# A change to a kernel

A Trainium2 kernel in raw Bass. Each change is traced through the code before it is run; then its result is given, and at the end why.

## The inputs

From the reference program:

~~~python
D_MODEL = 1024
BATCH = 1
SEQ = 2048
DEPTH = 1
DEC_BATCH = 8
DEC_SEQ = 8
PAST_LEN = 8192
PAGE_SIZE = 128
HEAD_DIM = 64
H_A = 8
Q_LORA = 384
KV_LORA = 256
QK_NOPE = 64
QK_ROPE = 32
V_HEAD = 64
H_B = 4
DILATED_PATTERNS = ((128, 1), (512, 4), (2048, 16))
WIN_MAX = 2048
ROT_DIM = HEAD_DIM // 4
H_C = 4
N_MEM = 256
MIX_A = H_A * V_HEAD
MIX_B = H_B * HEAD_DIM
MIX_C = H_C * HEAD_DIM
MIX_WIDTH = MIX_A + MIX_B + MIX_C
ROPE_THETA = 500000.0
EPS = 1e-6
Q_BLOCK = 128
ATT_SCALE = HEAD_DIM ** -0.5
MLA_SCALE = (QK_NOPE + QK_ROPE) ** -0.5
PROJ_SIZES = (Q_LORA, KV_LORA, QK_ROPE, MIX_B, MIX_B, MIX_B, MIX_C, MIX_WIDTH)
D_PROJ = sum(PROJ_SIZES)
SPLIT_POINTS = tuple(int(c) for c in np.cumsum(PROJ_SIZES)[:-1])
kernel_name = 'hymba_mla_dilated_memxattn_decode_step'
_drawn_inputs = setup_inputs
def setup_inputs(seed: int = 0) -> dict:
    key = jax.random.key(seed)
    ks = jax.random.split(key, 21)
    n_pages = PAST_LEN // PAGE_SIZE
    n_used = DEC_BATCH * n_pages
    n_pool = n_used + n_used // 4
    buf_len = min(WIN_MAX, PAST_LEN)
    def normal(k, shape, scale=1.0):
        return jax.random.normal(k, shape, jnp.float32) * scale
    def gain(k, n):
        return 1.0 + normal(k, (DEPTH, n), 0.01)
    page_table = jax.random.permutation(ks[5], n_pool)[:n_used].reshape(DEC_BATCH, n_pages).astype(jnp.int32)
    return {
        'x_prompt': normal(ks[0], (BATCH, SEQ, D_MODEL)),
        'x_sample': normal(ks[1], (DEC_BATCH, DEC_SEQ, D_MODEL)),
        'mem_prompt': normal(ks[2], (BATCH, N_MEM, D_MODEL)),
        'cache_ckv': normal(ks[3], (DEPTH, n_pool, PAGE_SIZE, KV_LORA)),
        'cache_krope': normal(ks[4], (DEPTH, n_pool, PAGE_SIZE, QK_ROPE)),
        'page_table': page_table,
        'cache_win_k': normal(ks[6], (DEPTH, DEC_BATCH, buf_len, H_B, HEAD_DIM)),
        'cache_win_v': normal(ks[7], (DEPTH, DEC_BATCH, buf_len, H_B, HEAD_DIM)),
        'cache_mem_k': normal(ks[8], (DEPTH, DEC_BATCH, N_MEM, H_C, HEAD_DIM)),
        'cache_mem_v': normal(ks[9], (DEPTH, DEC_BATCH, N_MEM, H_C, HEAD_DIM)),
        'norm_in': gain(ks[10], D_MODEL),
        'w_in': normal(ks[11], (DEPTH, D_MODEL, D_PROJ), D_MODEL ** -0.5),
        'q_a_norm': gain(ks[12], Q_LORA),
        'w_uq': normal(ks[13], (DEPTH, Q_LORA, H_A, QK_NOPE + QK_ROPE), Q_LORA ** -0.5),
        'kv_a_norm': gain(ks[14], KV_LORA),
        'w_uk': normal(ks[15], (DEPTH, KV_LORA, H_A, QK_NOPE), KV_LORA ** -0.5),
        'w_uv': normal(ks[16], (DEPTH, KV_LORA, H_A, V_HEAD), KV_LORA ** -0.5),
        'mem_norm': gain(ks[17], D_MODEL),
        'w_mem_kv': normal(ks[18], (DEPTH, D_MODEL, 2 * MIX_C), D_MODEL ** -0.5),
        'w_out': normal(ks[19], (DEPTH, MIX_WIDTH, D_MODEL), MIX_WIDTH ** -0.5),
        'norm_final': 1.0 + normal(ks[20], (D_MODEL,), 0.01),
    }
def setup_inputs(seed=0):
    import zlib
    import numpy as np
    out = dict(_drawn_inputs(seed))
    spreads = {}
    factors = {'cache_ckv': 7.248,
     'cache_krope': 8.0,
     'norm_in': 5.728,
     'q_a_norm': 8.0,
     'kv_a_norm': 5.792,
     'mem_norm': 5.769,
     'norm_final': 5.872}
    for name, (base, spread) in spreads.items():
        noise = np.random.default_rng([zlib.crc32(name.encode()), seed]).standard_normal(out[name].shape)
        drawn = base * np.exp(spread * noise) if base else spread * noise
        out[name] = jnp.asarray(drawn.astype(out[name].dtype))
    for name, factor in factors.items():
        out[name] = (out[name] * factor).astype(out[name].dtype)
    return out
~~~

## The kernel

This version passes the check below. Parts that the changes do not touch are left out, as marked.

~~~python
from collections import namedtuple
from contextlib import ExitStack
import math
import numpy as np
import concourse.bass as bass
from concourse import mybir
F32 = mybir.dt.float32
F32R = mybir.dt.float32r
I32 = mybir.dt.int32
ALU = mybir.AluOpType
ACT = mybir.ActivationFunctionType
AXX = mybir.AxisListType.X
AXY = mybir.AxisListType.XY
P = 128
D = 1024
DK = D // P
SEQ = 2048
NT_PROMPT = SEQ // P
DEC_B, DEC_T = 8, 8
NS = DEC_B * DEC_T
NT = NT_PROMPT + 1
TOK = NT * P
H_A, NOPE, ROPE, VH = 8, 64, 32, 64
QL, KVL = 384, 256
# ... lines 25 to 35 left out
UNIT = 32
# ... lines 37 to 44 left out
FEATURES = FB_KR * P + ROPE
# ... lines 46 to 53 left out
class Buffers:
# ... lines 55 to 63 left out
    def pad(self, name, size=UNIT):
        self.stack.enter_context(self.nc.sbuf_tensor(f"{self.prefix}_pad_{name}", [P, size // 4], F32, side=self.side))
    def ps(self, name, shape):
        return self.stack.enter_context(self.nc.psum_tensor(f"{self.prefix}_{name}", shape, F32))
    def sem(self, name):
        self.sems.append(self.nc.alloc_semaphore(f"{self.prefix}_{name}"))
        return self.sems[-1]
# ... lines 71 to 79 left out
def input_projection(nc, io, in_rms, mkT, mv, x_raw, ident, zero, owner, kept):
    RAW = 3
    with ExitStack() as stack:
# ... lines 83 to 91 left out
        rows = b.sb("rows", [P, 2, D])
# ... lines 93 to 111 left out
        RING = len(w_from)
# ... lines 113 to 126 left out
        x_loaded = [b.sem(f"x_loaded{i}") for i in range(2)]
        rot_loaded = [b.sem(f"rot_loaded{i}") for i in range(2)]
        rows_loaded = [b.sem(f"rows_loaded{i}") for i in range(2)]
        rows_used, x_high, x_low = b.sem("rows_used"), b.sem("x_high"), b.sem("x_low")
# ... lines 131 to 149 left out
            def load_x(n, u):
                sp.wait_ge(x_low, n + 1)
                sp.dma_start(x_raw[:, u, :, :], io["xT"].rearrange("(k p) t -> p k t", p=P)[:, :, bass.ds(n * P, P)]).then_inc(x_loaded[u], 16)
# ... lines 153 to 446 left out
class Host:
    CH, CW = 512, 256
# ... lines 449 to 453 left out
        self.page = self.buf[:, 0:SEQ]
# ... lines 455 to 463 left out
class LatentWeights:
    CH = 512
# ... lines 466 to 488 left out
def prompt_windows_and_memory(nc, io, mkT, mv, x_raw, projected, ahead, host, owner):
# ... lines 490 to 521 left out
    with ExitStack() as stack:
# ... lines 523 to 615 left out
        def gpsimd(pool):
# ... lines 617 to 620 left out
            def split_ahead(step):
# ... lines 622 to 639 left out
                elif step < 6 + 2 * ahead.QK:
                    k, low = divmod(step - 6, 2)
                    for gs, ns in ahead.QPARTS:
                        raw, by = ahead.wq_raw[:, :, k, ns], "p g (h n) -> p (g h) n"
                        high, rest = (part[:, k, gs, :].rearrange(by, n=ns.stop - ns.start) for part in (ahead.wq_hi, ahead.wq_lo))
# ... lines 645 to 670 left out
        def tensor(pe, product):
            def score(g):
# ... lines 673 to 685 left out
                for h in range(H_B):
                    rows = slice(HD * (h % 2), HD * (h % 2) + HD)
                    if seg == "mem":
                        x, at = (x_early, w) if w < DK else (x_late, w - DK)
                        mine, keys = x[rows, h // 2, at * P:(at + 1) * P], mkT[rows, h // 2, :]
                    elif seg == "d1":
                        mine, keys = qT[rows, h // 2, w * P:(w + 1) * P], kT[rows, h // 2, (w - n + 1) * P:(w + 1) * P]
                    else:
                        s = staged_at[g] % 2
                        mine, keys = q_tile[rows, s, h // 2, :], k_tile[rows, s, h // 2, (2 - n) * P:]
# ... lines 696 to 748 left out
        def scalar(act):
            def exponentials(g):
                n, u = blocks_of(g), g % 2
                low, total = stats(g)
# ... lines 753 to 773 left out
        def vector(dve):
            def keep_scores(g):
                seg, w = SLOTS[g]
                n, u = blocks_of(g), g % 2
                low, _ = stats(g)
# ... lines 779 to 826 left out
        rows = H_A * DEC_T
# ... lines 828 to 841 left out
class PromptState:
    CH = 512
# ... lines 844 to 852 left out
        cols = slice(c * self.CH, (c + 1) * self.CH)
# ... lines 854 to 857 left out
        cols = slice(c * self.CH, (c + 1) * self.CH)
        sp.dma_start(io["mla_qn"].rearrange("(g p) t -> p g t", p=P)[:, :, cols], self.q_nope[:]).then_inc(self.qn_stored, 16)
def prompt_latent_projections(nc, io, prompt, sample, ahead, host, owner):
    CH = 512
# ... lines 862 to 873 left out
    with ExitStack() as stack:
# ... lines 875 to 1040 left out
        def tensor(pe):
            def side_step(what, k):
# ... lines 1043 to 1057 left out
                elif what == "score":
                    pe.wait_ge(latent_kept, 2)
                    pe.wait_ge(q_rotated, 4)
                    for s in range(DEC_B):
                        mine = slice(s * DEC_T, (s + 1) * DEC_T)
# ... lines 1063 to 1143 left out
        def vector(dve, first):
# ... lines 1145 to 1181 left out
            def shares():
# ... lines 1183 to 1240 left out
def prompt_latent_attention(nc, io, prompt, sample, host, owner):
    QB = 2
    CW = QB * P
    CH = 512
    NI = SEQ // CW
    UNITS = [(m, i) for m in range(H_A // 2) for i in (range(NI) if m % 2 == 0 else reversed(range(NI)))]
# ... lines 1247 to 1253 left out
    STEPS_OF_SCORES = [(u, j, c) for u, (m, i) in enumerate(UNITS) for j in range(QB) for c in range(chunks(i, j))]
    SCORES = [(u, j, c, s) for u, j, c in STEPS_OF_SCORES for s in range(2)]
    PAIRS = [i + 1 for m, i in UNITS]
# ... lines 1257 to 1267 left out
    SCORED_AHEAD = 2
    def scored_by(t):
        for u in range(NU):
            end = slots_of[u] - SCORED_AHEAD
# ... lines 1272 to 1276 left out
    def order():
# ... lines 1278 to 1285 left out
        for n in range(len(GROUPS) + 1):
            turns = [(u, p) for u, both in GROUPS[n:n + 1] for p in both]
            values = [(u, p) for u, both in GROUPS[n - 1:n] for p in both] if n else []
            end = min(scored_by(2 * n + 2), len(STEPS_OF_SCORES))
# ... lines 1290 to 1312 left out
    with ExitStack() as stack:
# ... lines 1314 to 1331 left out
        RING = len(turned_into)
# ... lines 1333 to 1338 left out
        LOWS = NR // 2
# ... lines 1340 to 1491 left out
        def tensor(pe):
            def score(k):
# ... lines 1494 to 1505 left out
                mine, cols = slice(j * P, (j + 1) * P), slice(c * CH, c * CH + n)
                nh, nl, rh, rl = (part[:, u % QBUF, mine] for part in (qn_hi, qn_lo, qr_hi, qr_lo))
                kh, kl, kr = k_hi[m % 2][:, cols], k_lo[m % 2][:, cols], kr_parts[:, cols]
                parts = ((nh, kh), (rh, kr), (nh, kl), (nl, kh), (rl, kr))
# ... lines 1510 to 1573 left out
        def kept_lanes(u, p, lane):
            g, r = pair_at[u, p], ring_at["turn", u, p]
            dst = turned_into[g % RING].rearrange("p b (j l) -> p (b j) l", l=P)[:, :, 64 * lane:64 * lane + 64]
            return dst, turned[:, r % 2, lane, :].rearrange("p (m l) -> p m l", l=64)
        def scalar(act):
# ... lines 1579 to 1586 left out
            def keep_turned(u, p):
# ... lines 1588 to 1595 left out
                dst, src = kept_lanes(u, p, 0)
# ... lines 1597 to 1620 left out
        def vector(dve):
            def keep_scores(n):
# ... lines 1623 to 1630 left out
                low = bias[:, at:at + 1] if chunks(i, j) == 1 else lowest[:, at % LOWS, c:c + 1]
# ... lines 1632 to 1636 left out
            def keep_turned(u, p):
# ... lines 1638 to 1645 left out
                dst, src = kept_lanes(u, p, 1)
# ... lines 1647 to 1695 left out
        self.raw = [p[:, k, :] for p in self.pairs for k in range(2)]
        spare = host.page
        self.x = spare[:, 0:D].rearrange("p (k t) -> p k t", t=P)
        self.junk, self.y, self.rows = spare[:, D:], self.raw[0], self.pairs[1]
        self.blocks, self.mixed = self.raw[4], self.raw[5].rearrange("p (b c j t) -> p b c j t", b=4, c=2, t=UNIT)
        self.mix = host.buf[:, SEQ:SEQ + D]
# ... lines 1702 to 1707 left out
        self.x_loaded, self.w_low = b.sem("x_loaded"), b.sem("w_low")
        self.x_high, self.x_low, self.gained, self.w_high, self.mix_stored = (b.sem(n) for n in ("x_high", "x_low", "gained", "w_high", "mix_stored"))
def sample_attention(nc, io, sample, late, host, ahead, stack, memory, owner):
# ... lines 1711 to 1716 left out
    W = H_B * DEC_T
# ... lines 1718 to 1726 left out
    LAST = DEC_B - 1
# ... lines 1728 to 1748 left out
    low, den, share = (b.sb(n, [P, DEC_B]) for n in ("low", "den", "share"))
# ... lines 1750 to 1787 left out
        b.sem(n) for n in ("k_turned", "scores_done", "max_done", "biased", "exp_done", "shrunk", "p_done", "pT_kept", "pv_done", "acc_done"))
    win_turned, win_kept_act, win_kept_dve, win_scored, win_max, win_biased, win_exp_done, win_p_done, win_pT_kept, win_valued, win_acc = (
        b.sem(n) for n in ("win_turned", "win_kept_act", "win_kept_dve", "win_scored", "win_max", "win_biased", "win_exp_done", "win_p_done",
                           "win_pT_kept", "win_valued", "win_acc"))
    fin_link, fin_exp, swapped, merged, extra_read, last_swapped, last_merged, lat_kept, out_done, out_kept = (
        b.sem(n) for n in ("fin_link", "fin_exp", "swapped", "merged", "extra_read", "last_swapped", "last_merged", "lat_kept", "out_done", "out_kept"))
    win_k_loaded, win_v_loaded = b.sem("win_k_loaded"), b.sem("win_v_loaded")
    win_consts, ways_set, ways_loaded, ways_link, ways_log, q_zero, q_made = (
        b.sem(n) for n in ("win_consts", "ways_set", "ways_loaded", "ways_link", "ways_log", "q_zero", "q_made"))
    win_moved, win_link, win_exp, win_act, mem_scaled, win_dve, win_stored = (
        b.sem(n) for n in ("win_moved", "win_link", "win_exp", "win_act", "mem_scaled", "win_dve", "win_stored"))
# ... lines 1799 to 1817 left out
    def sync(sp, output):
        feat = io["featT"].rearrange("(f p) t -> p f t", p=P)
        def load_rows(dst, name, s, loaded):
            sparse = io[name][s, 0:SPARSE * 256, :].rearrange("(g k s) c -> s k g c", k=16, s=16)
            for t in range(DEC_T):
                sp.dma_start(dst[16 * t:16 * t + 16, 0:SPARSE, :], sparse[t]).then_inc(loaded, 16)
            dense = io[name][s, SPARSE * 256:, :].rearrange("(g p) c -> p g c", p=P)
            sp.dma_start(dst[:, SPARSE:, :], dense).then_inc(loaded, 16)
# ... lines 1826 to 1839 left out
        for dst, f in ((qbT, FB_QB), (kbT, FB_KB), (qcT, FB_QC)):
# ... lines 1841 to 1843 left out
        for dst, name in ((ways, "win_mult"), (ways_mask, "win_mask")):
# ... lines 1845 to 1879 left out
    def gpsimd(pool):
# ... lines 1881 to 1905 left out
        mix = io["mix"][new, :].rearrange("(b t) c -> t b c", t=DEC_T)
# ... lines 1907 to 2198 left out
    def vector(dve, output):
# ... lines 2200 to 2310 left out
        def combine(s):
            mine = acc_win[0:W, 0, s, 0:KVL]
# ... lines 2313 to 2367 left out
        past_falls(slice(LAST, DEC_B), extra_stats, 1)
        for k in range(TAIL[3], TAIL[4]):
            output.first_low(dve, k)
        past_shares(slice(LAST, DEC_B), extra_stats, 1)
# ... lines 2372 to 2374 left out
        for c in range(2):
            keep_latent(c, [LAST], 1).then_inc(lat_kept, 1)
# ... lines 2377 to 2379 left out
        dve.tensor_copy(late.sample_mix, outs[0:NS, :]).then_inc(out_kept, 1)
# ... lines 2381 to 2383 left out
def output_projection(nc, io, in_rms, late, host, samples, stack, owner):
    b = Buffers(nc, stack, "fin", owner=owner)
    fresh = b.sb("combined", [P, 4, 2, 4, 512], F32R)
    wg_hi, wg_lo = (b.sb(n, [P, DK - 1, D], F32R) for n in ("wg_hi", "wg_lo"))
    gain, ident = late.gain, host.ident
    f_gain = b.sb("f_gain", [P, D])
    pats = b.sb("pats", [P, 2, 256])
    x_hi = b.sb("x_hi", [P, DK, P], F32R)
    x_lo = b.sb("x_lo", [P, DK, P], F32R)
    gated = b.sb("gated", [P, D])[:]
    block_rows = [b.sb(f"blocks{i}", [P, D])[:] for i in range(2)]
# ... lines 2395 to 2401 stand in the diff
    NEW_AT = ORDER.index(LAST)
    PAIRS = NT_PROMPT // 2
    HALVES = [slice(0, D // 2), slice(D // 2, D)]
    gate = b.ps("gate", [P, 2, 2, 512])
    prod = b.ps("prod", [P, 4, 512])
    ring = [gate[:, i // 2, i % 2, :] for i in range(4)] + [prod[:, i, :] for i in range(4)]
    bank_of = lambda p, i: ring[(7 * p + i) % 8]
    tokens_of = [(late.x_hi[:], late.x_lo[:]), (x_hi[:], x_lo[:])]
    quarter = [late.ckv[:, i, :, :].rearrange("p m c -> p (m c)") for i in range(4)]
    Q11, Q12, Q21, Q22 = range(4)
    by_k = lambda ap: ap.rearrange("p (j n) -> p j n", j=4)
    two = lambda ap: ap.rearrange("p r n -> p (r n)").rearrange("p (j n) -> p j n", j=4)
    B11, B21, B22, T3, T1, T2, T4 = range(7)
    w_parts = [(fresh[:, i, 0, :, :], fresh[:, i, 1, :, :]) for i in range(4)] + [
        (two(wg_hi[:, 0:2, :]), two(wg_hi[:, 2:4, :])),
        (two(wg_hi[:, 4:6, :]), two(wg_lo[:, 0:2, :])),
        (two(wg_lo[:, 2:4, :]), two(wg_lo[:, 4:6, :]))]
    W_FROM = {B11: Q11, B21: Q21, B22: Q22, T3: Q12, T1: Q11, T2: Q22, T4: Q21}
    W_ORDER = [B11, B21, B22, T3, T2, T1, T4]
    PRODUCTS = [B11, T3, T2, T1, B21, T4, B22]
    READS, ADDS = 7, 4
    in_half = lambda ap: [ap.rearrange("p (h j t) -> p h j t", h=2, t=P)[:, h, :, :] for h in range(2)]
# ... lines 2424 to 2444 stand in the diff
    quarter_loaded = late.gate_loaded
    QUARTERS = [32 + 64, 16 + 64, 16 + 64, 16 + 64]
# ... lines 2447 to 2462 stand in the diff
        return (wg_hi[:, k - 1, cols], wg_lo[:, k - 1, cols]) if k else (late.wg_hi[:, cols], late.wg_lo[:, cols])
    def by_token_block(part, blocks=4):
# ... lines 2465 to 2494 stand in the diff
            c, d = divmod(i, 2)
            if i == 0:
                sp.wait_ge(late.w_low, 1)
            sp.wait_ge(w_low, 2 * i + 1)
            src = io["w_out"].rearrange("(q c j f) n -> c q f j n", q=4, c=2, f=UNIT)[c]
            for q in range(4):
# ... lines 2501 to 2573 stand in the diff
            pool.tensor_tensor(mix[:, OWN], mix[:, OWN], pats[:, 0, :], ALU.add).then_inc(pats_added, 1)
# ... lines 2575 to 2587 stand in the diff
            pool.tensor_tensor(sums[S2], sums[S1], a1, ALU.subtract).then_inc(sums_made, 1)
# ... lines 2589 to 2596 stand in the diff
                    pool.wait_ge(bank_read, READS * p + reads)
                pool.tensor_tensor(mine[:, i, cols], mine[:, i, cols], term, ALU.add).then_inc(rows_added, 1)
        merge(0)
        samples.store_heads(pool)
        for t in range(1, NT):
            if t != NEW_AT:
# ... lines 2603 to 2611 stand in the diff
            act.wait_ge(combined, {T3: 2, T1: 1, T2: 3, T4: 4}[c])
        elif c == T3:
            act.wait_ge(combined, 2)
        else:
            act.wait_ge(quarter_loaded[W_FROM[c]], QUARTERS[W_FROM[c]])
        act.activation(w_parts[c][0], by_k(quarter[W_FROM[c]]), ACT.Copy).then_inc(part_high, 1)
    def split_low(dve, c):
        dve.wait_ge(part_high, w_at[c])
        high, low = w_parts[c]
# ... lines 2621 to 2630 stand in the diff
                act.wait_ge(blocks_turned, t)
                act.activation(gated[:, HALVES[c]], gate[:, t % 2, c, :], ACT.Silu, scale=in_rms[:, ORDER[t]:ORDER[t] + 1]).then_inc(silu_done, 1)
# ... lines 2633 to 2646 stand in the diff
            for i, src in enumerate((new_raw[:, :, 0, :], new_raw[:, :, 1, :], new_sum)):
                if i == 2:
                    act.wait_ge(new_summed, 1)
                act.activation(by_token_block(new_parts[i], 2), by_feature_block(src), ACT.Copy).then_inc(new_high, 1)
        def fold_new(c):
            act.wait_ge(new_done, c + 1)
            act.wait_ge(gated_done, NT)
            if c:
                act.wait_ge(new_whole, 2 * c)
            act.activation(fold, prod[LOW, 2 + c, :], ACT.Copy).then_inc(new_folded, 1)
        def square(j, src, lanes=slice(0, P), col=None):
            col = j if col is None else col
            if col:
                act.wait_ge(squared, col)
            act.activation(junk[lanes, 0:src.shape[-1]], src, ACT.Square, accum_out=ss[lanes, col:col + 1]).then_inc(squared, 1)
# ... lines 2662 to 2664 left out
        def keep_first(p):
            act.wait_ge(prod_done, 7 * p + 1)
            if p:
                act.wait_ge(rows_added, ADDS * p)
            act.activation(first_kept, bank_of(p, 0), ACT.Copy).then_inc(kept_first, 1)
        split_x(1)
# ... lines 2671 to 2679 stand in the diff
                split_high(act, early[t])
        operand(0, 0)
        operand(0, 1)
        split_high(act, T2)
# ... lines 2684 to 2698 stand in the diff
            last = p + 1 == PAIRS
            if not last:
                for i in range(3):
# ... lines 2702 to 2721 stand in the diff
    def vector(dve):
# ... lines 2723 to 2729 stand in the diff
            if t != NEW_AT:
                dve.wait_ge(pats_added, 2 * merged_before(t) + 2)
            dve.tensor_tensor(gated, gated, mix[:], ALU.mult).then_inc(gated_done, 1)
            dve.wait_ge(gated_done, t + 1)
            if t >= 2:
                dve.wait_ge(blocks_stored[t % 2], stored_until(t - 2))
            dve.transpose(block_rows[t % 2], gated).then_inc(blocks_turned, 1)
        def combine(dst, plus, minus, *waits):
            for i in waits:
                dve.wait_ge(quarter_loaded[i], QUARTERS[i])
            dve.tensor_tensor(quarter[dst], quarter[plus], quarter[minus], ALU.subtract).then_inc(combined, 1)
# ... lines 2741 to 2747 stand in the diff
        def new_operands():
            for i, src in enumerate((new_raw[:, :, 0, :], new_raw[:, :, 1, :], new_sum)):
                dve.wait_ge(new_high, i + 1)
                part = new_parts[i]
                dve.tensor_tensor(part[:, :, LOW].rearrange("p j (b t) -> p b j t", t=UNIT), by_feature_block(src),
                                  by_token_block(part, 2).bitcast(F32), ALU.subtract).then_inc(new_low, 1)
        def add_new(c):
            mine = new_rows[NEW, HALVES[c]]
            if c == 0:
                dve.wait_ge(new_rows_loaded, 16)
            dve.wait_ge(new_done, c + 1)
            dve.tensor_tensor(mine, mine, prod[NEW, 2 + c, :], ALU.add).then_inc(new_whole, 1)
            dve.wait_ge(new_folded, c + 1)
            dve.wait_ge(new_whole, 2 * c + 1)
            dve.tensor_tensor(mine, mine, fold, ALU.add).then_inc(new_whole, 1)
        def means(j, squares, lanes=slice(0, P)):
            dve.wait_ge(squared, squares)
            dve.tensor_scalar(v[lanes, j:j + 1], ss[lanes, j:j + 1], 1.0 / D, EPS, ALU.mult, ALU.add).then_inc(meansq, 1)
        def scale(j, mine, lanes=slice(0, P), parts=(slice(0, D),)):
            dve.wait_ge(root, j + 1)
            dve.reciprocal(r[lanes, j:j + 1], sq[lanes, j:j + 1]).then_inc(inverted, 1)
            dve.wait_ge(inverted, j + 1)
            for cols in parts:
                dve.scalar_tensor_tensor(mine[:, cols], mine[:, cols], r[lanes, j:j + 1], f_gain[lanes, cols], ALU.mult, ALU.mult).then_inc(normed, 1)
        def middle_sums(p):
            dve.wait_ge(kept_first, p + 1)
            dve.wait_ge(prod_done, 7 * p + 3)
            if p:
                dve.wait_ge(rows_added, ADDS * p)
            else:
                dve.wait_ge(blocks_stored[0], stored_until(NT - 1))
            dve.tensor_tensor(u2, first_kept, bank_of(p, 2), ALU.add).then_inc(bank_read, 1)
# ... lines 2780 to 2795 stand in the diff
                split_low(dve, B21)
            if t == 5:
                split_low(dve, B22)
                combine(Q11, Q12, Q11, Q12)
            if t == 6:
                dve.wait_ge(combined, 1)
                combine(Q12, Q12, Q22)
            if t == 7:
                split_low(dve, T3)
            if t == 8:
                combine(Q22, Q22, Q11)
            if t == 9:
                dve.wait_ge(combined, 3)
                combine(Q21, Q21, Q22)
            if t == NT - 2:
                sum_new()
                new_operands()
        operand(0, 0)
        operand(0, 1)
        split_low(dve, T2)
# ... lines 2816 to 2826 stand in the diff
        scale(0, new_rows[NEW, :], NEW)
        for p in range(PAIRS):
            more = p + 1 < PAIRS
            j = 1 + 2 * p
# ... lines 2831 to 2837 stand in the diff
            add_bank(p, 5, 1, HALVES[0], adds=1)
            if more:
                operand(p + 1, 1)
                operand(p + 1, 2)
            else:
                means(j, j + 1)
            add_bank(p, 6, 0, HALVES[1], adds=3)
            if more:
                for i in range(3, 7):
# ... lines 2847 to 2861 stand in the diff
            high, low = tokens_of[t % 2]
            for c in range(2):
                if t >= 2:
                    pe.wait_ge(silu_done, 2 * (t - 2) + c + 1)
                for k in range(DK):
                    mm = mm3(pe, gate[:, t % 2, c, :], (high[:, k, :], low[:, k, :]), gate_weights(k, HALVES[c]), k == 0, k == DK - 1)
                mm.then_inc(gate_done, 1)
        def new_tokens():
            pe.wait_ge(new_low, 3)
            pe.wait_ge(part_low, w_at[T3])
            for c, terms in enumerate((((0, B11), (1, B21)), ((2, B22), (0, T3)))):
                for at, (i, w) in enumerate(terms):
# ... lines 2874 to 2879 left out
        def product(p, i):
            w = PRODUCTS[i]
            pe.wait_ge(op_low, 7 * p + i + 1)
            if p == 0:
                pe.wait_ge(part_low, w_at[w])
                if i == 0:
                    pe.wait_ge(silu_done, 2 * NT)
                if i == 6:
                    pe.wait_ge(new_whole, 4)
            elif i == 0 and p >= 2:
                pe.wait_ge(bank_read, READS * (p - 1))
            elif i == 1:
                pe.wait_ge(kept_first, p)
            elif i > 1:
                pe.wait_ge(bank_read, READS * (p - 1) + READ_BEFORE[i])
            high, low = operands[i]
# ... lines 2896 to 2931 left out
def program(nc, io):
    with ExitStack() as stack:
# ... lines 2934 to 2938 left out
        with ExitStack() as memory_stack:
# ... lines 2940 to 2942 left out
            x_raw = b.sb("x_raw", [P, 2, DK, P])
# ... lines 2944 to 2984 left out
        late = LateWeights(Buffers(nc, stack.enter_context(ExitStack()), "late", owner=keep), host)
# ... lines 2986 to 3015 left out
    rows = [16 * (16 * g + p % 16) + p // 16 for g in range(6) for p in range(P)] + list(range(1536, WIN + DEC_T))
    mult = np.zeros((DEC_T, len(rows)), np.float32)
    at = {r: j for j, r in enumerate(rows)}
# ... lines 3019 to 3071 left out
    arrays, io = {}, {}
# ... lines 3073 to 3075 left out
        io[name] = nc.dram_tensor(f"in_{name}", a.shape, mybir.dt.from_np(a.dtype), kind="ExternalInput").ap()
    for name, shape in OUTS.items():
        io[name] = nc.dram_tensor(name, shape, F32, kind="ExternalOutput").ap()
    for name, shape in SCRATCH.items():
        io[name] = nc.dram_tensor(name, shape, F32).ap()
# ... lines 3081 to 3090 left out
~~~

## The check

Each version is built for the chip and then run in the instruction-level simulator with its race detector on. The run must end, and the outputs must be finite and agree with the reference within bounds. A version can fail by a data race, a semaphore race, a deadlock, NaN or inf, wrong values, a read of memory that it has not written, or a refusal by the build. The simulator fills memory that was never written with NaN and refuses most reads of bytes that still belong to an earlier tile.

## Change 1, to the kernel above

~~~diff
--- before.py
+++ after.py
@@ -2395,7 +2395,9 @@
     shares = b.sb("shares", [P, 3, 2 * H_B])
     ss, v, sq, r = (b.sb(n, [P, NT + 1]) for n in ("ss", "v", "sq", "r"))
     table = b.sb("table", [P, 1])
-    x_raw, mix = late.x, late.mix
+    mix = late.mix
+    x_raws = [late.x, host.page[:, D:].rearrange("p (k t) -> p k t", t=P)]
+    x_raw_of = lambda t: x_raws[0 if t % 2 else 1]
     OWN = slice(MIX_A, MIX_A + 256)
     LAST = NT - 1
     ORDER = [*range(14), LAST, 14, 15]
@@ -2424,21 +2426,23 @@
     x_halves = lambda ap: [ap[:, 0:4, :], ap[:, 4:8, :]]
     operands = [in_half(late.wg_hi[:]), in_half(late.wg_lo[:]), x_halves(late.x_hi), x_halves(late.x_lo),
                 in_half(wg_hi[:, 6, :]), in_half(wg_lo[:, 6, :]), x_halves(x_hi)]
-    pair_raw = quarter[Q12].rearrange("p (i b c x) -> p i b c x", i=2, b=4, c=2)
+    RAW_IN = (Q12, Q22)
+    pair_raw = [quarter[q].rearrange("p (i b c x) -> p i b c x", i=2, b=4, c=2) for q in RAW_IN]
     sums = [host.page[:, i * 512:(i + 1) * 512].rearrange("p (b x) -> p b x", b=4) for i in range(4)]
     S1, S3, S2, S4 = range(4)
-    new_raw = host.page[:, D:D + 512].rearrange("p (b c x) -> p b c x", b=2, c=2)
-    new_sum = host.page[:, D + 512:D + 768].rearrange("p (b x) -> p b x", b=2)
+    new_raw = host.page[:, 0:512].rearrange("p (b c x) -> p b c x", b=2, c=2)
+    new_sum = host.page[:, 512:768].rearrange("p (b x) -> p b x", b=2)
     new_parts = [x_hi[:, 0:4, :], x_hi[:, 4:8, :], x_lo[:, 0:4, :]]
     NEW, LOW = slice(0, NS), slice(NS, 2 * NS)
     fold = pats[:].rearrange("p k n -> p (k n)")[NEW, :]
     new_rows = mix
-    rows = [quarter[q].rearrange("p (i n) -> p i n", i=2) for q in (Q22, Q11, Q21)]
+    rows = [quarter[q].rearrange("p (i n) -> p i n", i=2) for q in (Q11, Q21)]
     u2, u3 = (block_rows[0][:, i * 512:(i + 1) * 512] for i in range(2))
     first_kept = pats[:].rearrange("p k n -> p (k n)")
     junk = block_rows[1]
     consts, w_high, w_low = b.sem("consts"), b.sem("w_high"), b.sem("w_low")
-    x_loaded, mix_loaded, x_high, x_low = (b.sem(n) for n in ("x_loaded", "mix_loaded", "x_high", "x_low"))
+    x_loaded = [b.sem(f"x_loaded{i}") for i in range(2)]
+    mix_loaded, x_high, x_low = (b.sem(n) for n in ("mix_loaded", "x_high", "x_low"))
     pats_loaded, pats_scaled, pats_added = (b.sem(n) for n in ("pats_loaded", "pats_scaled", "pats_added"))
     gate_done, silu_done, gated_done, blocks_turned = (b.sem(n) for n in ("gate_done", "silu_done", "gated_done", "blocks_turned"))
     blocks_stored = [b.sem(f"blocks_stored{i}") for i in range(2)]
@@ -2447,16 +2451,17 @@
     part_high, part_low, combined = b.sem("part_high"), b.sem("part_low"), b.sem("combined")
     new_loaded, new_summed, new_high, new_low, new_rows_loaded, new_done, new_folded, new_whole = (
         b.sem(n) for n in ("new_loaded", "new_summed", "new_high", "new_low", "new_rows_loaded", "new_done", "new_folded", "new_whole"))
-    raw_loaded, sums_made, op_high, op_low, prod_done, kept_first, bank_read, rows_added = (
-        b.sem(n) for n in ("raw_loaded", "sums_made", "op_high", "op_low", "prod_done", "kept_first", "bank_read", "rows_added"))
-    rows_loaded = [b.sem(f"rows_loaded{i}") for i in range(3)]
-    rows_stored = [b.sem(f"rows_stored{i}") for i in range(3)]
+    raw_loaded = [b.sem(f"raw_loaded{i}") for i in range(2)]
+    sums_made, op_high, op_low, prod_done, kept_first, bank_read, rows_added = (
+        b.sem(n) for n in ("sums_made", "op_high", "op_low", "prod_done", "kept_first", "bank_read", "rows_added"))
+    rows_loaded = [b.sem(f"rows_loaded{i}") for i in range(2)]
+    rows_stored = [b.sem(f"rows_stored{i}") for i in range(2)]
     new_stored = b.sem("new_stored")
     squared, meansq, root, inverted, normed = (b.sem(n) for n in ("squared", "meansq", "root", "inverted", "normed"))
-    mix_count = lambda t: 32 * (t + 1) - (16 if t >= NEW_AT else 0)
+    mix_count = lambda t: 48 * (t + 1) - (32 if t >= NEW_AT else 0)
     merged_before = lambda t: t - (1 if t > NEW_AT else 0)
     turned_tokens = lambda n: io["mT"][n * P:(n + 1) * P, :]
-    stores_of = lambda t: 128 if t == NEW_AT else 256
+    stores_of = lambda t: 32 if t == NEW_AT else 64
     stored_until = lambda t: sum(stores_of(i) for i in range(t % 2, t + 1, 2))
     w_at = {c: i + 1 for i, c in enumerate(W_ORDER)}
     def gate_weights(k, cols):
@@ -2465,30 +2470,41 @@
         return part[:, :, 0:blocks * UNIT].rearrange("p j (b t) -> p b j t", t=UNIT)
     def by_feature_block(raw):
         return raw.rearrange("p b (j t) -> p b j t", t=UNIT)
-    def source_of(i):
-        return [pair_raw[:, 0, :, 0, :], sums[S3], sums[S2], sums[S1], pair_raw[:, 0, :, 1, :], pair_raw[:, 1, :, 1, :], sums[S4]][i]
+    def source_of(p, i):
+        raw = pair_raw[p % 2]
+        return [raw[:, 0, :, 0, :], sums[S3], sums[S2], sums[S1], raw[:, 0, :, 1, :], raw[:, 1, :, 1, :], sums[S4]][i]
     SUMS_OF = [0, 2, 3, 1, 0, 0, 4]
+    def load_patterns(sp, t):
+        n = ORDER[t]
+        at = slice(n * P, (n + 1) * P)
+        if n == LAST:
+            return
+        if t:
+            sp.wait_ge(pats_added, 2 * merged_before(t))
+        for k, name in enumerate(("pat16", "pat4")):
+            sp.dma_start(pats[:, k, :], io[name][at, 0:256]).then_inc(pats_loaded, 16)
+        sp.dma_start(shares[:].rearrange("p g c -> p (g c)"), io["shares"][at, :]).then_inc(pats_loaded, 16)
     def load_mix(sp, t):
         n = ORDER[t]
         at = slice(n * P, (n + 1) * P)
+        if t:
+            sp.wait_ge(gated_done, t)
         if n == LAST:
             sp.wait_ge(late.mix_stored, 16)
             sp.dma_start(mix[:], io["mix"][at, :]).then_inc(mix_loaded, 16)
             return
-        sp.dma_start(mix[:, OWN], io["pat1"][at, :]).then_inc(pats_loaded, 16)
-        for k, name in enumerate(("pat16", "pat4")):
-            sp.dma_start(pats[:, k, :], io[name][at, 0:256]).then_inc(pats_loaded, 16)
-        sp.dma_start(shares[:].rearrange("p g c -> p (g c)"), io["shares"][at, :]).then_inc(pats_loaded, 16)
+        sp.dma_start(mix[:, OWN], io["pat1"][at, :]).then_inc(mix_loaded, 16)
         for cols in (slice(0, OWN.start), slice(OWN.stop, D)):
             sp.dma_start(mix[:, cols], io["mix"][at, cols]).then_inc(mix_loaded, 16)
     def load_x(sp, t):
         n = ORDER[t]
-        sp.dma_start(x_raw, io["xT"].rearrange("(k p) t -> p k t", p=P)[:, :, n * P:(n + 1) * P]).then_inc(x_loaded, 16)
+        sp.dma_start(x_raw_of(t), io["xT"].rearrange("(k p) t -> p k t", p=P)[:, :, n * P:(n + 1) * P]).then_inc(x_loaded[t % 2], 16)
     def load_second(sp):
         sp.wait_ge(late.x_low, 1)
         load_x(sp, 1)
     def load_merged(sp):
         samples.wait_rows_used(sp)
+        load_patterns(sp, 0)
         load_mix(sp, 0)
     def sync(sp):
         def load_quarter(i):
@@ -2501,73 +2517,78 @@
                 sp.dma_start(by_k(quarter[i])[UNIT * q:UNIT * q + UNIT, :, :], src[q][:, :, HALVES[d]]).then_inc(quarter_loaded[i], 16)
         def store_blocks(t):
             sp.wait_ge(blocks_turned, t + 1)
-            dst = turned_tokens(ORDER[t]).rearrange("(f i) (b x) -> f b i x", f=4, b=4)
+            dst = turned_tokens(ORDER[t]).rearrange("(f i) (b x) -> b i f x", f=4, b=4)
             for q in range(NS // UNIT if t == NEW_AT else 4):
-                for f in range(4):
-                    sp.dma_start(dst[f][q], block_rows[t % 2][UNIT * q:UNIT * q + UNIT, f * 256:(f + 1) * 256]).then_inc(blocks_stored[t % 2], 16)
+                sp.dma_start(dst[q], block_rows[t % 2][UNIT * q:UNIT * q + UNIT, :].rearrange("i (f x) -> i f x", f=4)).then_inc(blocks_stored[t % 2], 16)
         def load_pair(p):
-            if p:
-                sp.wait_ge(op_low, 7 * p)
-                sp.wait_ge(sums_made, 4 * p)
+            if p > 1:
+                sp.wait_ge(op_low, 7 * (p - 1) - 1)
+                sp.wait_ge(sums_made, 4 * (p - 1))
             else:
-                sp.wait_ge(part_low, w_at[T3])
+                sp.wait_ge(part_low, w_at[(T3, T2)[p]])
             for t in (ORDER.index(2 * p), ORDER.index(2 * p + 1)):
                 sp.wait_ge(blocks_stored[t % 2], stored_until(t))
-            sp.dma_start(quarter[Q12].rearrange("p (i x) -> p i x", i=2),
-                         io["mT"][2 * p * P:(2 * p + 2) * P, :].rearrange("(i p) x -> p i x", p=P)).then_inc(raw_loaded, 16)
+            sp.dma_start(quarter[RAW_IN[p % 2]].rearrange("p (i x) -> p i x", i=2),
+                         io["mT"][2 * p * P:(2 * p + 2) * P, :].rearrange("(i p) x -> p i x", p=P)).then_inc(raw_loaded[p % 2], 16)
         def load_rows(p):
-            if p < 3:
-                sp.wait_ge(part_low, w_at[(T2, T1, T4)[p]])
+            if p < 2:
+                sp.wait_ge(part_low, w_at[(T1, T4)[p]])
             else:
-                sp.wait_ge(rows_stored[p % 3], 32 * (p // 3))
-            sp.dma_start(rows[p % 3], io["x"][2 * p * P:(2 * p + 2) * P, :].rearrange("(i p) x -> p i x", p=P)).then_inc(rows_loaded[p % 3], 16)
+                sp.wait_ge(rows_stored[p % 2], 32 * (p // 2))
+            sp.dma_start(rows[p % 2], io["x"][2 * p * P:(2 * p + 2) * P, :].rearrange("(i p) x -> p i x", p=P)).then_inc(rows_loaded[p % 2], 16)
         def store_tile(p, i, done, cols=slice(0, D)):
             n = 2 * p + i
             sp.wait_ge(normed, done)
-            return sp.dma_start(io["y_out"][n * P:(n + 1) * P, cols], rows[p % 3][:, i, cols])
+            return sp.dma_start(io["y_out"][n * P:(n + 1) * P, cols], rows[p % 2][:, i, cols])
+        sp.wait_ge(late.mix_stored, 16)
+        load_x(sp, 2)
         for t in range(1, NT):
-            if t + 1 < NT:
+            if t + 2 < NT:
                 sp.wait_ge(x_low, t)
-                load_x(sp, t + 1)
+                load_x(sp, t + 2)
+            load_patterns(sp, t)
             if t == NT - 1:
+                sp.wait_ge(x_low, NT - 2)
                 sp.wait_ge(blocks_stored[NEW_AT % 2], stored_until(NEW_AT))
                 sp.dma_start(new_raw.rearrange("p b c x -> p (b c x)"), turned_tokens(LAST)[:, 0:512]).then_inc(new_loaded, 16)
                 load_pair(0)
-            sp.wait_ge(gated_done, t)
             load_mix(sp, t)
             store_blocks(t - 1)
             if t <= 4:
                 load_quarter(t - 1)
             if t == 4:
                 sp.dma_start(f_gain[:], io["final_gain"].rearrange("(o n) -> o n", o=1).broadcast_to([P, D])).then_inc(consts, 16)
+        load_pair(1)
         sp.wait_ge(gated_done, NT)
         sp.dma_start(new_rows[NEW, :], io["x"][LAST * P:LAST * P + NS, :]).then_inc(new_rows_loaded, 16)
+        load_rows(0)
         store_blocks(NT - 1)
-        load_rows(0)
-        load_pair(1)
         load_rows(1)
         sp.wait_ge(normed, 1)
         sp.dma_start(io["y_out"][LAST * P:LAST * P + NS, :], new_rows[NEW, :]).then_inc(new_stored, 16)
         for p in range(1, PAIRS):
             if p + 1 < PAIRS:
                 load_pair(p + 1)
+            store_tile(p - 1, 1, 2 * p).then_inc(rows_stored[(p - 1) % 2], 16)
+            store_tile(p - 1, 0, 2 * p + 1).then_inc(rows_stored[(p - 1) % 2], 16)
+            if p + 1 < PAIRS:
                 load_rows(p + 1)
-            store_tile(p - 1, 1, 2 * p).then_inc(rows_stored[(p - 1) % 3], 16)
-            store_tile(p - 1, 0, 2 * p + 1).then_inc(rows_stored[(p - 1) % 3], 16)
         end = PAIRS - 1
-        store_tile(end, 1, 2 * PAIRS).then_inc(rows_stored[end % 3], 16)
+        store_tile(end, 1, 2 * PAIRS).then_inc(rows_stored[end % 2], 16)
         for c, cols in enumerate(HALVES):
-            store_tile(end, 0, 2 * PAIRS + 1 + c, cols).then_inc(rows_stored[end % 3], 16)
+            store_tile(end, 0, 2 * PAIRS + 1 + c, cols).then_inc(rows_stored[end % 2], 16)
         sp.wait_ge(new_stored, 16)
-        for i in range(3):
-            mine = len(range(i, PAIRS, 3))
-            sp.wait_ge(rows_stored[i], 32 * mine + (16 if i == end % 3 else 0))
+        for i in range(2):
+            mine = len(range(i, PAIRS, 2))
+            sp.wait_ge(rows_stored[i], 32 * mine + (16 if i == end % 2 else 0))
     def gpsimd(pool):
         def merge(t):
             m = merged_before(t)
-            pool.wait_ge(pats_loaded, m * 64 + 64)
             by_head = lambda ap: ap.rearrange("p (h d) -> p h d", d=HD)
-            for k, mine in enumerate((mix[:, OWN], pats[:, 0, :], pats[:, 1, :])):
+            pool.wait_ge(pats_loaded, m * 48 + 48)
+            for k, mine in ((1, pats[:, 0, :]), (2, pats[:, 1, :]), (0, mix[:, OWN])):
+                if k == 0:
+                    pool.wait_ge(mix_loaded, mix_count(t))
                 pool.tensor_tensor(by_head(mine), by_head(mine), shares[:, k, 0:H_B].rearrange("p (h o) -> p h o", o=1).broadcast_to([P, H_B, HD]),
                                    ALU.mult).then_inc(pats_scaled, 1)
             pool.wait_ge(pats_scaled, m * 3 + 3)
@@ -2575,13 +2596,13 @@
             pool.wait_ge(pats_added, m * 2 + 1)
             pool.tensor_tensor(mix[:, OWN], mix[:, OWN], pats[:, 1, :], ALU.add).then_inc(pats_added, 1)
         def make_sums(p):
-            pool.wait_ge(raw_loaded, 16 * (p + 1))
+            pool.wait_ge(raw_loaded[p % 2], 16 * (p // 2 + 1))
             if p:
                 pool.wait_ge(op_low, 7 * p)
             else:
                 pool.wait_ge(x_low, NT - 1)
                 pool.wait_ge(new_low, 3)
-            (a1, a2), (b1, b2) = ([pair_raw[:, i, :, c, :] for c in range(2)] for i in range(2))
+            (a1, a2), (b1, b2) = ([pair_raw[p % 2][:, i, :, c, :] for c in range(2)] for i in range(2))
             pool.tensor_tensor(sums[S1], b1, b2, ALU.add).then_inc(sums_made, 1)
             pool.tensor_tensor(sums[S3], b1, a1, ALU.subtract).then_inc(sums_made, 1)
             pool.wait_ge(sums_made, 4 * p + 1)
@@ -2589,8 +2610,8 @@
             pool.wait_ge(sums_made, 4 * p + 3)
             pool.tensor_tensor(sums[S4], a2, sums[S2], ALU.subtract).then_inc(sums_made, 1)
         def add_rows(p):
-            mine = rows[p % 3]
-            pool.wait_ge(rows_loaded[p % 3], 16 * (p // 3 + 1))
+            mine = rows[p % 2]
+            pool.wait_ge(rows_loaded[p % 2], 16 * (p // 2 + 1))
             pool.wait_ge(bank_read, READS * p + 2)
             for reads, i, cols, term in ((2, 1, HALVES[0], u3), (3, 1, HALVES[1], u3), (4, 0, HALVES[1], u2), (5, 0, HALVES[0], first_kept)):
                 if reads > 2:
@@ -2603,9 +2624,9 @@
                 merge(t)
         make_sums(0)
         for p in range(PAIRS):
-            add_rows(p)
             if p + 1 < PAIRS:
                 make_sums(p + 1)
+            add_rows(p)
     def split_high(act, c):
         if c in (T1, T2, T4):
             act.wait_ge(gate_done, 2 * NT)
@@ -2621,10 +2642,10 @@
         dve.tensor_tensor(low, by_k(quarter[W_FROM[c]]), high.bitcast(F32), ALU.subtract).then_inc(part_low, 1)
     def scalar(act):
         def split_x(t):
-            act.wait_ge(x_loaded, t * 16)
+            act.wait_ge(x_loaded[t % 2], (t + 1) // 2 * 16)
             if t >= 2:
                 act.wait_ge(gate_done, 2 * (t - 1))
-            act.activation(tokens_of[t % 2][0], x_raw, ACT.Copy).then_inc(x_high, 1)
+            act.activation(tokens_of[t % 2][0], x_raw_of(t), ACT.Copy).then_inc(x_high, 1)
         def gates(t):
             for c in range(2):
                 act.wait_ge(gate_done, 2 * t + c + 1)
@@ -2633,14 +2654,14 @@
         def operand(p, i):
             if SUMS_OF[i]:
                 act.wait_ge(sums_made, 4 * p + SUMS_OF[i])
-            act.wait_ge(raw_loaded, 16 * (p + 1))
+            act.wait_ge(raw_loaded[p % 2], 16 * (p // 2 + 1))
             if p:
                 act.wait_ge(prod_done, 7 * (p - 1) + i + 1)
             else:
                 act.wait_ge(gate_done, 2 * NT)
                 if i == 6:
                     act.wait_ge(new_done, 2)
-            act.activation(by_token_block(operands[i][0]), by_feature_block(source_of(i)), ACT.Copy).then_inc(op_high, 1)
+            act.activation(by_token_block(operands[i][0]), by_feature_block(source_of(p, i)), ACT.Copy).then_inc(op_high, 1)
         def new_operands():
             act.wait_ge(new_loaded, 16)
             act.wait_ge(gate_done, 2 * (NT - 1))
@@ -2671,9 +2692,9 @@
         samples.wait_all_used(act)
         early = {2: B11, 4: B21, 5: B22, 7: T3}
         for t in range(NT):
-            gates(t)
             if t + 2 < NT:
                 split_x(t + 2)
+            gates(t)
             if t == NT - 2:
                 new_operands()
             if t in early:
@@ -2684,15 +2705,15 @@
         operand(0, 2)
         split_high(act, T1)
         operand(0, 3)
-        fold_new(0)
         operand(0, 4)
         split_high(act, T4)
+        operand(0, 5)
+        fold_new(0)
         fold_new(1)
-        operand(0, 5)
+        operand(0, 6)
         act.wait_ge(new_whole, 4)
         act.wait_ge(blocks_stored[1], stored_until(NT - 2))
         square(0, new_rows[NEW, :], NEW)
-        operand(0, 6)
         keep_first(0)
         roots(0, NEW)
         for p in range(PAIRS):
@@ -2702,20 +2723,20 @@
                     operand(p + 1, i)
             act.wait_ge(bank_read, READS * p + 6)
             act.wait_ge(rows_added, ADDS * p + 2)
-            square(1 + 2 * p, rows[p % 3][:, 1, :])
+            square(1 + 2 * p, rows[p % 2][:, 1, :])
             if last:
                 act.wait_ge(rows_added, ADDS * p + 4)
-                square(2 + 2 * p, rows[p % 3][:, 0, HALVES[0]])
+                square(2 + 2 * p, rows[p % 2][:, 0, HALVES[0]])
                 roots(1 + 2 * p)
                 act.wait_ge(bank_read, READS * p + 7)
-                square(2 + 2 * p, rows[p % 3][:, 0, HALVES[1]], col=3 + 2 * p)
+                square(2 + 2 * p, rows[p % 2][:, 0, HALVES[1]], col=3 + 2 * p)
                 roots(2 + 2 * p)
             else:
                 for i in range(3, 7):
                     operand(p + 1, i)
                 act.wait_ge(bank_read, READS * p + 7)
                 act.wait_ge(rows_added, ADDS * p + 4)
-                square(2 + 2 * p, rows[p % 3][:, 0, :])
+                square(2 + 2 * p, rows[p % 2][:, 0, :])
                 keep_first(p + 1)
                 roots(1 + 2 * p)
                 roots(2 + 2 * p)
@@ -2723,7 +2744,7 @@
         def split_x(t):
             dve.wait_ge(x_high, t)
             high, low = tokens_of[t % 2]
-            dve.tensor_tensor(low, x_raw, high.bitcast(F32), ALU.subtract).then_inc(x_low, 1)
+            dve.tensor_tensor(low, x_raw_of(t), high.bitcast(F32), ALU.subtract).then_inc(x_low, 1)
         def gates(t):
             dve.wait_ge(silu_done, 2 * t + 2)
             dve.wait_ge(mix_loaded, mix_count(t))
@@ -2741,7 +2762,7 @@
         def operand(p, i):
             dve.wait_ge(op_high, 7 * p + i + 1)
             high, low = operands[i]
-            dve.tensor_tensor(by_token_block(low), by_feature_block(source_of(i)), by_token_block(high).bitcast(F32), ALU.subtract).then_inc(op_low, 1)
+            dve.tensor_tensor(by_token_block(low), by_feature_block(source_of(p, i)), by_token_block(high).bitcast(F32), ALU.subtract).then_inc(op_low, 1)
         def sum_new():
             dve.wait_ge(new_loaded, 16)
             dve.tensor_tensor(new_sum, new_raw[:, :, 0, :], new_raw[:, :, 1, :], ALU.add).then_inc(new_summed, 1)
@@ -2780,16 +2801,18 @@
             dve.wait_ge(bank_read, READS * p + 1)
             dve.tensor_tensor(u3, u2, bank_of(p, 1), ALU.add).then_inc(bank_read, 1)
         def add_bank(p, at, i, cols, adds=0):
-            mine = rows[p % 3][:, i, cols]
+            mine = rows[p % 2][:, i, cols]
             if adds:
                 dve.wait_ge(rows_added, ADDS * p + adds)
             dve.wait_ge(prod_done, 7 * p + at + 1)
             dve.tensor_tensor(mine, mine, bank_of(p, at), ALU.add).then_inc(bank_read, 1)
         split_x(1)
         for t in range(NT):
-            gates(t)
             if t + 2 < NT:
                 split_x(t + 2)
+            if t == NT - 1:
+                break
+            gates(t)
             if t == 2:
                 split_low(dve, B11)
             if t == 4:
@@ -2816,11 +2839,12 @@
         operand(0, 2)
         split_low(dve, T1)
         operand(0, 3)
-        add_new(0)
+        gates(NT - 1)
         operand(0, 4)
         split_low(dve, T4)
+        operand(0, 5)
+        add_new(0)
         add_new(1)
-        operand(0, 5)
         operand(0, 6)
         dve.wait_ge(consts, 16)
         means(0, 1, NEW)
@@ -2831,7 +2855,7 @@
             middle_sums(p)
             if more:
                 operand(p + 1, 0)
-            dve.wait_ge(rows_loaded[p % 3], 16 * (p // 3 + 1))
+            dve.wait_ge(rows_loaded[p % 2], 16 * (p // 2 + 1))
             add_bank(p, 3, 1, HALVES[1])
             add_bank(p, 3, 0, HALVES[1])
             add_bank(p, 4, 0, HALVES[0])
@@ -2847,15 +2871,15 @@
                     operand(p + 1, i)
                 means(j, j + 1)
                 means(j + 1, j + 2)
-                scale(j, rows[p % 3][:, 1, :])
-                scale(j + 1, rows[p % 3][:, 0, :])
+                scale(j, rows[p % 2][:, 1, :])
+                scale(j + 1, rows[p % 2][:, 0, :])
             else:
-                scale(j, rows[p % 3][:, 1, :])
+                scale(j, rows[p % 2][:, 1, :])
                 dve.wait_ge(squared, j + 3)
                 dve.tensor_tensor(ss[:, j + 1:j + 2], ss[:, j + 1:j + 2], ss[:, j + 2:j + 3], ALU.add).then_inc(combined, 1)
                 dve.wait_ge(combined, 5)
                 means(j + 1, j + 3)
-                scale(j + 1, rows[p % 3][:, 0, :], parts=HALVES)
+                scale(j + 1, rows[p % 2][:, 0, :], parts=HALVES)
     def tensor(pe):
         def gates(t):
             pe.wait_ge(x_low, t)
~~~

### Trace

1. Hunks in diff order.
 - `x_raws`: even t uses `host.page[:, D:]`, odd t uses `late.x`.
 - `pair_raw` becomes two slots, Q12 and Q22. `new_raw`/`new_sum` move to page columns 0:768. `rows` becomes two slots, Q11 and Q21.
 - `x_loaded` and `raw_loaded` become two semaphores each; `rows_loaded` and `rows_stored` drop from three to two.
 - `mix_count` and `stores_of` change. `load_patterns` is split off `load_mix`; pat1 now counts on `mix_loaded`.
 - `store_blocks` issues one DMA per q. `load_pair`, `load_rows`, sync order and final waits change.
 - Pool: merge order, raw waits, and `make_sums(p+1)` ahead of `add_rows(p)`.
 - ACT/DVE: `split_x(t+2)` ahead of `gates(t)`. DVE `gates(NT-1)` moves after `operand(0, 3)`. `fold_new`/`add_new` move after `operand(0, 5)`.

2. X ring. `load_second` puts x(1) in `late.x`; `load_x(sp, 2)` fills page D:; iteration t waits `x_low >= t` and loads t+2 into the slot of t. The waits are `(t + 1) // 2 * 16`: t=1 gives 16 on sem 1, t=2 gives 16 on sem 0, t=3 gives 32, t=16 gives 128 on sem 0 (eight even loads). `x_low` t means both the ACT read (through `x_high`) and the DVE read are finished. The ring is exact.

3. Can x(2) land on live bytes in page D:, which are also `late.junk`? The DMA is preceded by `sp.wait_ge(late.mix_stored, 16)`. The users of `late.junk` and the lines incrementing `mix_stored` are left out. Pool runs `merge(0)` and then `samples.store_heads(pool)`; `merge(0)` needs only `load_merged` data. The printed lines show neither a cycle nor a later user of junk.

4. Does the early split form a cycle? ACT `split_x(t+2)` waits `gate_done >= 2(t+1)`. PE `gates(t)` needs `x_low >= t` and silu of t-2, both earlier in ACT and DVE order. Sync reaches x(t+2) after iteration t-1, which needs `gated_done >= t-1` and `blocks_turned >= t-1`, that is DVE gates up to t-2. At t=14, `split_x(16)` waits gate_done 30. No cycle; the loop ends at t=14 and PE goes on to gates(16).

5. Mix counts. Regular tiles give three DMAs, 48; tile 14 (LAST) gives 16. `mix_count(14)` = 720-32 = 688 = 672+16. `mix_count(16)` = 816-32 = 784 = 16*48+16. `load_mix(t)` waits `gated_done >= t`, so earlier loads have been observed and old mix is consumed. Patterns: three DMAs, 48 per merge; `load_patterns(t)` waits `pats_added >= 2*merged_before(t)`, 28 at t=15 (14 merges) and 30 at t=16. Those adds follow all three scalings, so pats and shares are free. Pool waits for pat1 before scaling k=0, and the adds wait `pats_scaled` 3m+3. The counts close.

6. Store layout. Old: dst[f][b] over (i, x) from `block_rows[32b+i, f*256+x]`. New: `b i f x` from the same partitions viewed as (f x). The same elements map. Four DMAs give 64, two for LAST give 32, matching `stores_of`. Partitions stay in dim 0, as the Trainium skill's DMA page requires.

7. `new_raw` now lies in the odd x slot. The last odd tile is 15, and the added `sp.wait_ge(x_low, NT - 2)` is 15. `blocks_stored[0]` reaches `stored_until(14)` through the store in iteration 15. DVE `sum_new` at t=15 waits on iteration 16, which needs gates(14) and merge(15) only. `make_sums(0)` overwrites this area after `x_low` 16 and `new_low` 3. Covered.

8. Pair slots. `load_pair(0)` waits part_low 4 (T3); `load_pair(1)` waits 5 (T2), after DVE has read Q22 in `combine(Q21, Q21, Q22)` and its T2 low split. For p=2 the waits are op_low 6 and sums_made 4. Is 6 enough, rather than 7? Raw reads are operands 0, 4 and 5; operand 6 reads S4. Op_low 6 covers DVE and, through op_high, ACT; sums_made 4 covers Pool's reads. For p=7 the waits are 41 and 24: pair 5 has operands 36..42, and its sixth is 41. `raw_loaded` for p=7 is 64, four loads on slot 1. ACT may run its wait for 16 in operand(0, 6) after load 2 has started, but ACT has already seen 16 and the target was met by load 0 alone.

9. Moved `gates(NT - 1)` on DVE. Operands 0..3 need gate_done 34, which PE reaches without DVE gates(16). `gated` holds silu of tile 16, and ACT does not write it again. `load_pair(1)` needs T2's low split, before the moved gates. Then sync waits gated_done 17, loads `new_rows` over mix, issues `load_rows(0)` with part_low 6 met, stores block 16 and waits 7 for T4. DVE operand 4, T4 and operand 5 need none of the later sync work. The transpose waits `stored_until(14)`, and `middle_sums(0)` waits `stored_until(16)` before u2 overwrites it.

10. Folds. ACT fold(0), fold(1) and DVE add_new(0), add_new(1) pair through `new_folded` and `new_whole`; operand 6 follows on both engines. PE product 5 writes prod bank 1 and the folds read banks 2 and 3; product 6 into prod bank 2 waits `new_whole` 4. Fold reads partitions 64..127 and add_new 0..63, different quadrants, which the Trainium skill's PSUM page measures as clean.

11. Pool order. `make_sums(1)` waits op_low 7 and does not need add_rows(0). `make_sums(2)` waits 14, and operand(1, 6) needs rows_added from add_rows(0), already done. Middle: make_sums(4) needs op_low 28, from DVE trip 2, which needs add_rows(2), earlier on Pool. The last trip has no further sums.

12. Row slots. `load_rows(2)` waits rows_stored[0] 32 after both stores of pair 0. `load_rows(7)` waits 96 on slot 1, pairs 1, 3 and 5. Sync trip p loads pair p+1 before waiting on normed of p-1, so DVE trip p-1 was fed in the trip before. Ends: slot 0 gives 128; slot 1 gives 128+16, for pair 7's three stores. Semaphore total: +1 +1 -1 -1 = 0, and no new tile is allocated.

13. The riskiest new access is x(2) over `late.junk`, held by the `late.mix_stored` wait whose producer is unprinted; next is the reload of Q12 at op_low 6, closed by operand 6 reading S4. No printed line leads to a failure, so the forecast is a pass.

Verdict before the run: it passes the check (chance of passing: 83 in 100).

### Result

The version passed the check. It also gave the right result on a Trainium2 chip.

## Why change 1 passed

A near version failed with a semaphore race:

~~~text
SemaphoreRace: Activation (I-23500) waits for semaphore $230 fin_x_loaded >= 32, which can be met by SP (I-16087) (incremented it to 32) and also by SP (I-16089) (incremented it to 48): on hardware the wait may pass after either.
~~~

From that version to this one:

~~~diff
--- before.py
+++ after.py
@@ -2442,5 +2442,6 @@
     junk = block_rows[1]
     consts, w_high, w_low = b.sem("consts"), b.sem("w_high"), b.sem("w_low")
-    x_loaded, mix_loaded, x_high, x_low = (b.sem(n) for n in ("x_loaded", "mix_loaded", "x_high", "x_low"))
+    x_loaded = [b.sem(f"x_loaded{i}") for i in range(2)]
+    mix_loaded, x_high, x_low = (b.sem(n) for n in ("mix_loaded", "x_high", "x_low"))
     pats_loaded, pats_scaled, pats_added = (b.sem(n) for n in ("pats_loaded", "pats_scaled", "pats_added"))
     gate_done, silu_done, gated_done, blocks_turned = (b.sem(n) for n in ("gate_done", "silu_done", "gated_done", "blocks_turned"))
@@ -2451,6 +2452,7 @@
     new_loaded, new_summed, new_high, new_low, new_rows_loaded, new_done, new_folded, new_whole = (
         b.sem(n) for n in ("new_loaded", "new_summed", "new_high", "new_low", "new_rows_loaded", "new_done", "new_folded", "new_whole"))
-    raw_loaded, sums_made, op_high, op_low, prod_done, kept_first, bank_read, rows_added = (
-        b.sem(n) for n in ("raw_loaded", "sums_made", "op_high", "op_low", "prod_done", "kept_first", "bank_read", "rows_added"))
+    raw_loaded = [b.sem(f"raw_loaded{i}") for i in range(2)]
+    sums_made, op_high, op_low, prod_done, kept_first, bank_read, rows_added = (
+        b.sem(n) for n in ("sums_made", "op_high", "op_low", "prod_done", "kept_first", "bank_read", "rows_added"))
     rows_loaded = [b.sem(f"rows_loaded{i}") for i in range(2)]
     rows_stored = [b.sem(f"rows_stored{i}") for i in range(2)]
@@ -2497,5 +2499,5 @@
     def load_x(sp, t):
         n = ORDER[t]
-        sp.dma_start(x_raw_of(t), io["xT"].rearrange("(k p) t -> p k t", p=P)[:, :, n * P:(n + 1) * P]).then_inc(x_loaded, 16)
+        sp.dma_start(x_raw_of(t), io["xT"].rearrange("(k p) t -> p k t", p=P)[:, :, n * P:(n + 1) * P]).then_inc(x_loaded[t % 2], 16)
     def load_second(sp):
         sp.wait_ge(late.x_low, 1)
@@ -2528,5 +2530,5 @@
                 sp.wait_ge(blocks_stored[t % 2], stored_until(t))
             sp.dma_start(quarter[RAW_IN[p % 2]].rearrange("p (i x) -> p i x", i=2),
-                         io["mT"][2 * p * P:(2 * p + 2) * P, :].rearrange("(i p) x -> p i x", p=P)).then_inc(raw_loaded, 16)
+                         io["mT"][2 * p * P:(2 * p + 2) * P, :].rearrange("(i p) x -> p i x", p=P)).then_inc(raw_loaded[p % 2], 16)
         def load_rows(p):
             if p < 2:
@@ -2595,5 +2597,5 @@
             pool.tensor_tensor(mix[:, OWN], mix[:, OWN], pats[:, 1, :], ALU.add).then_inc(pats_added, 1)
         def make_sums(p):
-            pool.wait_ge(raw_loaded, 16 * (p + 1))
+            pool.wait_ge(raw_loaded[p % 2], 16 * (p // 2 + 1))
             if p:
                 pool.wait_ge(op_low, 7 * p)
@@ -2641,5 +2643,5 @@
     def scalar(act):
         def split_x(t):
-            act.wait_ge(x_loaded, t * 16)
+            act.wait_ge(x_loaded[t % 2], (t + 1) // 2 * 16)
             if t >= 2:
                 act.wait_ge(gate_done, 2 * (t - 1))
@@ -2653,5 +2655,5 @@
             if SUMS_OF[i]:
                 act.wait_ge(sums_made, 4 * p + SUMS_OF[i])
-            act.wait_ge(raw_loaded, 16 * (p + 1))
+            act.wait_ge(raw_loaded[p % 2], 16 * (p // 2 + 1))
             if p:
                 act.wait_ge(prod_done, 7 * (p - 1) + i + 1)
~~~

The riskiest place is the deeper x prefetch. `x_raws` holds two tiles, so SP issues x(3) after `x_low` 1 while x(2) may still be landing.

In the near version both increments went to one semaphore. ACT's wait `t * 16` at t=2 is 32, and the message says an SP increment to 32 or another to 48 can meet it. These are likely the x(2) and x(3) loads. The Trainium skill's DMA page gives the deciding rule: with two DMAs in flight on one semaphore, the later one's partial increments can fill the count before the earlier has landed, so each in-flight slot needs its own.

`x_loaded[t % 2]` with `(t + 1) // 2 * 16` supplies that. The next increment of x(2)'s semaphore is x(4), issued only after `x_low` 2, which lies behind ACT's own wait through `x_high`. `raw_loaded[p % 2]` does the same for pairs. `load_pair(1)` waits for `part_low` 5, T2's low split, which both ACT and DVE reach only after `operand(0, 0)`, so pair 0 has landed by then. Pair 2 waits for `op_low` 6 and `sums_made` 4, by which time ACT and Pool have passed pair 0's wait.

The kernel before the change had one x tile and one raw pair, each reloaded only after its readers finished. One semaphore was therefore enough.

The trace in hindsight. Step 2 decided it: per-slot counts 16, 16, 32 and 128, with each reload behind `x_low` of that slot's previous tile. Step 8 did the same for pairs and tested ACT's late repeat of the wait for 16. Neither step says that x(2) and x(3) can be in flight together and would make one shared count ambiguous. That is the near version's fault. Step 3 rested on left-out lines for the producer of `late.mix_stored` and the users of `late.junk`. The pass settles that doubt for the checker, and the correct chip result shows no harm in that run.

To carry over. When a change deepens a DMA prefetch from one buffer to two, check that each in-flight slot has its own semaphore, and that the next increment of that semaphore is ordered behind every first wait for the current value, or behind the increments that the wait counts.
